# A change to a kernel

A Trainium2 kernel in raw Bass. Each change is traced through the code before it is run; then its result is given, and at the end why.

## The inputs

From the reference program:

~~~python
D_MODEL = 1024
BATCH = 1
SEQ = 512
DEPTH = 1
DEC_BATCH = 8
DEC_SEQ = 1
PAST_LEN = 4096
PAGE_SIZE = 128
D_RNN = D_MODEL
RG_BLOCKS = 16
RG_BW = D_RNN // RG_BLOCKS
CONV_W = 4
RG_C = 8.0
GLA_HEADS = 4
GLA_DK = D_MODEL // 2
GLA_DV = D_MODEL
GLA_DKH = GLA_DK // GLA_HEADS
GLA_DVH = GLA_DV // GLA_HEADS
GLA_RANK = 16
GLA_TAU = 16.0
GLA_CHUNK = 64
N_GROUPS = 4
EXP_PER_GROUP = 8
N_EXPERTS = N_GROUPS * EXP_PER_GROUP
D_EXPERT = 512
TOP_K = 2
MOE_BLOCK = 128
ALPHA = (2.0 * DEPTH) ** 0.25
BETA = (8.0 * DEPTH) ** -0.25
LN_EPS = 1e-5
RMS_EPS = 1e-6
N_IN = 2 * D_RNN + 2 * GLA_DK + 2 * GLA_DV + GLA_RANK + 2 * D_MODEL
kernel_name = 'hawk_gla_hiermoe_deepnorm_adaln_step'
F32 = jnp.float32
~~~

The reference program's inputs, by name, type and shape:

~~~text
x_prompt: float32 [1, 512, 1024]
x_sample: float32 [8, 1, 1024]
state_conv: float32 [1, 8, 3, 1024]
state_rglru: float32 [1, 8, 1024]
state_gla: float32 [1, 8, 4, 128, 256]
c_prompt: float32 [1, 1024]
c_sample: float32 [8, 1024]
w_mod: float32 [1, 1024, 6144]
b_mod: float32 [1, 6144]
w_in: float32 [1, 1024, 7184]
b_in: float32 [1, 7184]
conv_w: float32 [1, 4, 1024]
conv_b: float32 [1, 1024]
rg_wa: float32 [1, 16, 64, 64]
rg_ba: float32 [1, 1024]
rg_wx: float32 [1, 16, 64, 64]
rg_bx: float32 [1, 1024]
rg_lambda: float32 [1, 1024]
gla_wa2: float32 [1, 16, 512]
gla_ba: float32 [1, 512]
gla_norm_g: float32 [1, 256]
p_a: float32 [1, 1024, 1024]
p_b: float32 [1, 1024, 1024]
w_o: float32 [1, 1024, 1024]
ln1_g: float32 [1, 1024]
ln1_b: float32 [1, 1024]
w_grp: float32 [1, 1024, 4]
b_grp: float32 [1, 4]
w_exp: float32 [1, 1024, 32]
b_exp: float32 [1, 32]
we_gate: float32 [1, 32, 1024, 512]
we_up: float32 [1, 32, 1024, 512]
we_down: float32 [1, 32, 512, 1024]
ln2_g: float32 [1, 1024]
ln2_b: float32 [1, 1024]
~~~

## The kernel

This version passes the check below. Parts that the changes do not touch are left out, as marked.

~~~python
from contextlib import ExitStack
import concourse.bass as bass
from concourse import mybir
F32 = mybir.dt.float32
I32 = mybir.dt.int32
ACT = mybir.ActivationFunctionType
ALU = mybir.AluOpType
AX = mybir.AxisListType.X
P = 128
D = 1024
KD = D // P
T = 512
NS = 8
NT = T + NS
HALF = NT // 2
TILES = 5
ORDER = (4, 0, 1, 2, 3)
# ... lines 18 to 22 left out
CH = 64
NCH = T // CH
RANK = 16
TAU = 16.0
NG = 4
EPG = 8
NE = NG * EPG
DE = 512
CAP = 32
QT = P // CAP
QD = D // QT
SLOTS = 3
SLOT_KEYS = SLOTS + 1
PAIRS = 2 * NT
# ... lines 37 to 43 stand in the diff
LN_EPS = 1e-5
RMS_EPS = 1e-6
BIG = 1e30
MAX = 3.4e38
WT = KD * 512
# ... lines 49 to 56 left out
R_BIN = 49
R_MISC = 56
# ... lines 59 to 106 left out
def ring_plan():
    last, turns, plan = {}, {}, []
    for t in range(len(WTILES)):
        s = ring_slot(t)
        turns[s] = turns.get(s, 0) + 1
        plan.append((s, last.get(s), turns[s]))
        last[s] = t
    return plan
RING = ring_plan()
def build(nc, t, outs):
# ... lines 117 to 121 left out
    with ExitStack() as ctx:
        def sem(name):
            return ctx.enter_context(nc.semaphore(name))
        MEM = 53100
        mem = ctx.enter_context(nc.sbuf_tensor("mem", [P, MEM], F32))
        ps = ctx.enter_context(nc.psum_tensor("ps", [P, 8, 512], F32))
        def area(at, *shape):
            n = 1
            for s in shape:
                n *= s
            v = mem[:, at:at + n]
            if len(shape) == 2:
                v = v.rearrange("p (a b) -> p a b", b=shape[1])
            if len(shape) == 3:
                v = v.rearrange("p (a b c) -> p a b c", b=shape[1], c=shape[2])
            return v
# ... lines 138 to 141 left out
        TB = B + 8320
# ... lines 143 to 170 left out
        GE = 6 * WT + KD * NT
# ... lines 172 to 177 left out
        lnp = area(GE, 2, D)
        H0 = GE + 2 * D
        bc = area(H0, 3, D)
        hf = [area(H0 + 3072 + 1024 * j, D) for j in range(2)]
        hfT = [area(H0 + 5120 + 1024 * j, KD, P) for j in range(2)]
        lt = area(H0 + 7168, D)
        assert H0 + 8192 <= Z0
        U = 9 * WT
        X0 = Z0 + 4160
        x_tok = area(X0, TILES, D)
# ... lines 188 to 201 left out
        def keep(*shape):
            n = 1
            for s in shape:
                n *= s
            v = area(small[0], *shape)
            small[0] += n
            assert small[0] <= MEM, small[0]
            return v
        ident = keep(P)
        ones = keep(P)
        upper = keep(P)
# ... lines 213 to 215 left out
        cs = keep(KD, 9)
        modT = keep(16, 9)
        alpha_w = keep(KD, RANK)
        route_w = keep(KD, NG + NE)
        route_b = keep(NG + NE)
        lam = keep(6, 8)
        rl = keep(KD, 11)
        hl = keep(KD, 9)
        tmp8 = keep(4, 8)
        ela = keep(HEADS, NS)
# ... lines 226 to 232 stand in the diff
        wa2 = area(2 * WT + 2048, 512)
        al = area(2 * WT + 2560, NT)
        scan_mask = area(2 * WT + 3080, NT)
        v_samp = keep(D)
        g2s = v_samp
        q_base = keep(1)
        rt = [TB]
        def rtmp(*shape):
            n = 1
            for s in shape:
                n *= s
            v = area(rt[0], *shape)
            rt[0] += n
            assert rt[0] <= TB + 2944, rt[0] - TB
            return v
# ... lines 248 to 254 stand in the diff
        ml = rtmp(TILES, NE)
        e_eq = rtmp(TILES, NE)
# ... lines 257 to 264 stand in the diff
        plan_i = rtmp(6).bitcast(I32)
# ... lines 266 to 280 stand in the diff
        gidx = [area(U + 5512 + j, 1).bitcast(I32) for j in range(2)]
        sidx = [area(U + 5514 + j, 1).bitcast(I32) for j in range(2)]
        plan = area(U + 5516, 3 * NBLK + 4).bitcast(I32)
        BLK_KEY, LD_EXPERT, LD_AFTER = (k * NBLK for k in range(3))
# ... lines 285 to 291 stand in the diff
        w_in_slot = [sem(f"w_in_slot{s}") for s in range(3)]
        w_used = sem("w_used")
        rows_clear = sem("rows_clear")
        pack_in = sem("pack_in")
# ... lines 296 to 306 left out
        dve_step = sem("dve_step")
        xn_ready = sem("xn_ready")
        rstd_q = sem("rstd_q")
        rstd_a = sem("rstd_a")
# ... lines 311 to 368 left out
        ge_a = sem("ge_a")
        m_ready = sem("m_ready")
# ... lines 371 to 374 left out
        blocks_ready = sem("blocks_ready")
# ... lines 376 to 379 left out
        xg_in = pair("xg_in")
# ... lines 381 to 405 left out
        def rows(i):
            return P if i < 4 else NS
        def slot_banks(job):
            s = 2 * (INDEX[job] % 3)
            return ps[:, s:s + 2, :]
        def two_halves(job):
            return slot_banks(job)[:, :, 0:HALF]
        def halves(v):
            return v.rearrange("p (h n) -> p h n", h=2)
        def await_job(eng, job):
# ... lines 416 to 421 stand in the diff
            for i in range(4):
                sp.dma_start(x_tok[:, i, :], t["x_prompt"][0, i * P:(i + 1) * P, :]).then_inc(x_in[i], 16)
            sp.dma_start(x_tok[0:NS, 4, :], t["x_sample"].rearrange("b o d -> (b o) d")).then_inc(x_in[4], 16)
            for k in range(KD):
                sp.dma_start(early_w[k], t["w_mod"][0, k * P:(k + 1) * P, 0:EARLY]).then_inc(early_in[k], 16)
            def load_tile(n):
                name, col = WTILES[n]
                s, before, _ = RING[n]
                if before is not None:
                    sp.wait_ge(w_used, before + 1)
# ... lines 432 to 443 left out
            sp.dma_start(route_w[:, :, 0:NG], t["w_grp"][0].rearrange("(p k) n -> p k n", p=P)).then_inc(small_in, 16)
            sp.dma_start(route_w[:, :, NG:NG + NE], t["w_exp"][0].rearrange("(p k) n -> p k n", p=P)).then_inc(small_in, 16)
            sp.dma_start(route_b[:, 0:NG], t["b_grp"][0:1, :].to_broadcast([P, NG])).then_inc(small_in, 16)
            sp.dma_start(route_b[:, NG:NG + NE], t["b_exp"][0:1, :].to_broadcast([P, NE])).then_inc(small_in, 16)
# ... lines 448 to 457 left out
            sp.dma_start(bias_v, t["b_in"][0:1, 3 * D:4 * D].to_broadcast([P, D])).then_inc(bias_in, 16)
# ... lines 459 to 470 left out
            sp.dma_start(vs_dram, v_samp[0:NS, :]).then_inc(vs_out, 16)
            load_tile(MOD_TILES + 9)
            def load_v(b):
                sp.dma_start(vb.rearrange("p h w -> p (h w)"), vs_dram[b:b + 1, :].to_broadcast([P, D])).then_inc(vb_in, 16)
# ... lines 475 to 498 left out
            for v, name in enumerate(("ln1_g", "ln1_b")):
                sp.dma_start(lnp[:, v, :], t[name][0:1, :].to_broadcast([P, D])).then_inc(lnp_in, 16)
# ... lines 501 to 512 left out
            def store_hf(p):
                i = ORDER[p]
                sp.wait_ge(hf_ready, p + 1)
                sp.dma_start(hf_dram[i * P:i * P + rows(i), :], hf[p % 2][0:rows(i), :]).then_inc(hf_out[p % 2], 16)
            sp.wait_ge(job_done, INDEX[("pb", 7)] + 1)
            sp.dma_start(mod_s[0:NS].rearrange("p v d -> p (v d)"), mod_dram[0:NS, 2 * D:5 * D]).then_inc(mod_back, 16)
# ... lines 519 to 528 left out
            sp.wait_ge(job_done, INDEX[("wo", ORDER[4])] + 1)
# ... lines 530 to 532 left out
            load_expert(1, 2, 1)
            sp.wait_ge(out_sem, 16 * 4)
            load_expert(2, 0, 2)
            sp.wait_ge(job_done, INDEX[("lg", ORDER[4])] + 1)
            for j in range(2):
                sp.wait_ge(hf_out[j], 16 * (3 - j))
            load_expert(2, 1, 2)
            sp.wait_ge(blocks_ready, 1)
            for j in range(2):
                sp.wait_ge(xg_in[j], 16)
            load_expert(2, 2, 2)
            sp.wait_ge(started, 1)
            n = sp.value_load(plan[0:1, N_LD:N_LD + 1], min_val=0, max_val=NE)
            with sp.Fori(1, NE // SLOTS + 1) as i:
                for j in range(SLOTS):
                    with sp.If(n > i * SLOTS + j):
                        e = sp.value_load(plan[0:1, bass.ds(i * SLOTS + (j + LD_EXPERT), 1)], min_val=0, max_val=NE - 1)
                        after = sp.value_load(plan[0:1, bass.ds(i * SLOTS + (j + LD_AFTER), 1)], min_val=0, max_val=NBLK)
                        for m in range(3):
                            if m != 1:
                                sp.wait_ge(gu_done if m == 0 else dn_done, after + 2)
                                sp.sem_inc(sp_turns, 1)
                            sp.wait_ge(we_in[3 * j + m], i * 16)
# ... lines 556 to 561 stand in the diff
                sp.sem_inc(sp_turns, 1)
            for i in LAST_ORDER:
                r = rows(i)
                sp.dma_start(yp[i][0:r], pair_dram[2 * P * i:2 * P * i + 2 * r, :].rearrange("(p k) d -> p k d", k=2))\
                  .then_inc(yp_in[i], 16)
            for p, i in enumerate(LAST_ORDER):
                sp.wait_ge(y_out_ready, p + 1)
                r = rows(i)
# ... lines 570 to 573 left out
            for j in range(2):
                sp.wait_ge(st_out[j], 16 * (NS // 2))
        @block.gpsimd
        def _(pool):
            steps = [0]
            def link(ins):
                steps[0] += 1
                ins.then_inc(pool_step, 1)
# ... lines 582 to 587 stand in the diff
            link(pool.affine_select(out=ident[:], in_=ident[:], compare_op=ALU.not_equal, fill=1.0, base=0,
                               pattern=[[-1, P]], channel_multiplier=1))
            link(pool.affine_select(out=upper[:], in_=ones[:], compare_op=ALU.is_ge, fill=0.0, base=-1,
                               pattern=[[1, P]], channel_multiplier=-1))
            link(pool.affine_select(out=sel8[0:9, :], in_=ones[0:9, :], compare_op=ALU.is_ge, fill=0.0, base=-8,
                               pattern=[[0, P]], channel_multiplier=1))
            for q in range(2):
                m = maskT[64 * q:64 * q + 64, :]
                link(pool.affine_select(out=m, in_=m, compare_op=ALU.is_ge, fill=0.0, base=0,
                                   pattern=[[1, CH]], channel_multiplier=-1))
# ... lines 598 to 613 left out
            pool.wait_ge(yb_ready, 2 * TILES)
            ii = iota_i.bitcast(I32)
            link(pool.iota(ii[:, 0:NG], pattern=[[1, NG]], base=-99, channel_multiplier=0))
# ... lines 617 to 627 stand in the diff
            link(pool.iota(ii[:, 0:10], pattern=[[SLOTS, 10]], base=SLOTS, channel_multiplier=0))
# ... lines 629 to 641 stand in the diff
            pool.sem_inc(gu_done, 2)
            pool.sem_inc(dn_done, 2)
            pool.sem_inc(started, 1)
# ... lines 645 to 650 left out
            def gather(j):
                pool.sem_inc(pool_turns, 1)
                pool.indirect_dma_start(xg[j], None, hf_dram.rearrange("t (q d) -> (t q) d", q=QT),
                                        bass.IndirectOffsetOnAxis(ap=gidx[j][:, 0:1], axis=0),
                                        bounds_check=QT * NT - 1, oob_is_err=False).then_inc(xg_in[j], 16)
            for j in range(2):
                pool.tensor_copy(gidx[j], idx[:, j, 0:1]).then_inc(gidx_copied, 1)
                pool.wait_ge(gidx_copied, j + 1)
                gather(j)
            pool.dma_start(g2b, mod_dram[8:9, 5 * D:6 * D].to_broadcast([P, D])).then_inc(g2_in, 16)
            pool.wait_ge(out_sem, 16 * 4)
            pool.dma_start(g2s[0:NS, :], mod_dram[0:NS, 5 * D:6 * D]).then_inc(g2_in, 16)
            for j, name in enumerate(("ln2_g", "ln2_b")):
                pool.dma_start(ln2[:, j, :], t[name][0:1, :].to_broadcast([P, D])).then_inc(moved[j], 16)
            pool.wait_ge(blocks_ready, 1)
# ... lines 666 to 668 left out
            def scatter(i, j):
# ... lines 670 to 674 left out
                pool.indirect_dma_start(
                    pair_dram.rearrange("t (q d) -> (t q) d", q=QT),
                    bass.IndirectOffsetOnAxis(ap=sidx[j][:, 0:1], axis=0),
                    yb[j], None, bounds_check=QT * PAIRS - 1, oob_is_err=False).then_inc(moved[j], 16)
# ... lines 679 to 697 left out
        def _(sc):
            steps = [0]
            def link(ins):
                steps[0] += 1
                ins.then_inc(act_step, 1)
                sc.wait_ge(act_step, steps[0])
# ... lines 704 to 717 left out
            def root_x(n, a, b):
                sc.wait_ge(rstd_q, n + 1)
                sc.activation(xmv[:, a:b, 2], xmv[:, a:b, 1], ACT.Sqrt).then_inc(rstd_a, 1)
# ... lines 721 to 737 left out
            for i in range(TILES):
# ... lines 739 to 742 left out
                sc.activation(hT[:, :, i * P:i * P + rows(i)], v, ACT.Copy).then_inc(freed(("xt", i)), 1)
            sc.wait_ge(early_done, 1)
            for g in range(2):
                sc.activation(mod_sb[0:9, g * 512:(g + 1) * 512], ps[32 * g:32 * g + 9, 6, :], ACT.Copy).then_inc(mod_ready, 1)
            sc.wait_ge(modT_ready, 1)
            sc.wait_ge(slot_free[INDEX[("xt", 4)] % 3], INDEX[("xt", 4)] // 3 + 1)
            for k in range(0, KD, 2):
                sc.activation(hT[:, k, 0:T], hT[:, k, 0:T], ACT.Identity, bias=modT[:, k, 8:9],
                              scale=modT[:, 8 + k, 8:9]).then_inc(hT_act, 1)
            sc.wait_ge(lam_q, 1)
            link(sc.activation(lam[:, 2, :], lam[:, 1, :], ACT.Exp))
            sc.activation(lam[:, 3, :], lam[:, 2, :], ACT.Ln, bias=1.0).then_inc(lam_a, 1)
            def sqrt_step(c):
                sc.wait_ge(th_ready, c + 1)
                sc.activation(rg["sq"][c % 2], rg["th"][c % 2], ACT.Sqrt).then_inc(sqrt_ready, 1)
            for g in range(2):
                for c in range(4 * g, 4 * g + 4):
                    await_job(sc, ("rx", c))
                    link(sc.activation(halves(A[:, c, :]), two_halves(("rx", c)), ACT.Identity,
                                       bias=fp[:, c, R_BIN:R_BIN + 1]))
# ... lines 763 to 768 left out
                for c in range(4 * g, 4 * g + 4):
                    await_job(sc, ("ry", c))
                    link(sc.activation(halves(O[:, c, :]), two_halves(("ry", c)), ACT.Gelu_apprx_tanh,
                                       bias=fp[:, c, R_BIN + 1:R_BIN + 2]))
# ... lines 773 to 780 left out
                    for name, job, row in (("r", "ra", R_BA), ("i", "ri", R_BX)):
                        await_job(sc, (job, c))
                        link(sc.activation(halves(rg[name][c % 2]), two_halves((job, c)), ACT.Sigmoid,
                                           bias=fp[:, c, row:row + 1]))
                        sc.sem_inc(freed((job, c)), 1)
                    sc.activation(rg["a"][c % 2], rg["r"][c % 2], ACT.Exp, scale=lam[:, 5, c:c + 1]).then_inc(gates_ready, 1)
                    sc.activation(rg["th"][c % 2], rg["r"][c % 2], ACT.Tanh, scale=lam[:, 4, c:c + 1]).then_inc(gates_ready, 1)
# ... lines 788 to 790 left out
            for c in range(8):
                await_job(sc, ("qk", c))
                sc.activation(halves(Q[:, c, :]), two_halves(("qk", c)), ACT.Identity,
                              bias=fp[:, c, R_BIN + 2:R_BIN + 3]).then_inc(freed(("qk", c)), 1)
            await_job(sc, ("al", 0))
            link(sc.activation(halves(al[0:RANK, :]), two_halves(("al", 0))[0:RANK], ACT.Identity,
                               bias=fp[0:RANK, 6, R_MISC:R_MISC + 1]))
# ... lines 798 to 800 left out
            for c in range(HEADS):
                await_job(sc, ("la", c))
                sc.activation(halves(L[:, c, :]), two_halves(("la", c)), ACT.Identity,
                              bias=fp[:, c, R_MISC:R_MISC + 1]).then_inc(freed(("la", c)), 1)
            sc.wait_ge(nabs_ready, 1)
            link(sc.activation(EX[:], EX[:], ACT.Exp))
            sc.activation(EX[:], EX[:], ACT.Ln, bias=1.0).then_inc(log_ready, 1)
            sc.wait_ge(bcum_ready, 1)
            sc.activation(L[:], EX[:], ACT.Exp, scale=1.0 / TAU).then_inc(e1_ready, 1)
            sc.activation(K2[:], EX[:], ACT.Exp, scale=-1.0 / TAU).then_inc(e1_ready, 1)
            sc.wait_ge(dexp_q, 1)
            sc.activation(EX[:, :, 0:T], EX[:, :, 0:T], ACT.Exp, scale=1.0 / TAU).then_inc(e2_ready, 1)
# ... lines 813 to 822 left out
            for n in range(NCH):
                gate(n)
                sc.wait_ge(o_done, n + 1)
                for h in range(2):
                    link(sc.activation(squared, ps[:, 7, DVH * h:DVH * h + DVH], ACT.Square,
                                       accum_out=ssq[:, 2 * n + h:2 * n + h + 1]))
                sc.activation(o_tok[:, n, :], ps[:, 7, :], ACT.Copy).then_inc(o_copied, 1)
# ... lines 830 to 833 left out
            sc.activation(rstd, ssq, ACT.Sqrt).then_inc(rms_ready, 1)
# ... lines 835 to 840 left out
            def merge_gate(job, c):
                dst, row = (Z, 5) if job == "ga" else (Q, 6)
                await_job(sc, (job, c))
                link(sc.activation(halves(dst[:, c, :]), two_halves((job, c)), ACT.Sigmoid,
                                   bias=fp[:, c, R_BIN + row:R_BIN + row + 1]))
                sc.sem_inc(freed((job, c)), 1)
# ... lines 847 to 862 left out
            for k, (job, m) in enumerate((("rlT", 11), ("hlT", 9))):
                await_job(sc, (job, 0))
                link(sc.activation(outrow[k][0:m, :].rearrange("p (h n) -> p h n", h=2), slot_banks((job, 0))[0:m], ACT.Copy))
                sc.sem_inc(freed((job, 0)), 1)
# ... lines 867 to 869 left out
            for g in range(4):
                ins = sc.activation(lt[0:NS, g * 256:(g + 1) * 256], slot_banks(("wo", 4))[32 * g:32 * g + NS, 0, 0:256], ACT.Copy)
                if g < 3:
                    ins.then_inc(mix_ready, 1)
                else:
# ... lines 875 to 884 stand in the diff
                v = slot_banks(("ht", i)).rearrange("p h (k n) -> p (h k) n", k=4)[:, :, 0:rows(i)]
                link(sc.activation(hfT[p % 2][:, :, 0:rows(i)], v, ACT.Copy))
                sc.sem_inc(freed(("ht", i)), 1)
                sc.sem_inc(hfT_ready, 1)
            sc.wait_ge(ge_q, 1)
            sc.activation(g_e[:], g_e[:], ACT.Exp).then_inc(ge_a, 1)
            sc.wait_ge(ge_q, 2)
            sc.activation(g_m[:, 6, :], g_m[:, 5, :], ACT.Exp).then_inc(ge_a, 1)
            sc.wait_ge(blocks_ready, 1)
# ... lines 894 to 901 left out
            def two_blocks(i):
                for j in range(2):
                    with sc.If(n > i * 2 + j):
                        sc.wait_ge(gu_done, i * 2 + (j + 3))
                        sc.wait_ge(act_ready[j], i + 1)
                        sc.activation(sg[j][64:128, :], ps[0:64, 2 + j, 0:QD], ACT.Silu).then_inc(sg_ready[j], 1)
# ... lines 908 to 912 left out
                        sc.activation(acT[j].rearrange("p c h s -> p (c h s)"), ps[:, 6 + j, 0:P], ACT.Copy)\
                          .then_inc(acT_ready[j], 1)
            with sc.Fori(0, NBLK // 2 // RUN) as run:
# ... lines 916 to 921 stand in the diff
                if p:
                    for k in range(2):
                        sc.activation(share[p][k][0:r, 0:r], ident[0:r, 0:r], ACT.Copy, scale=wpair[0:r, i, k:k + 1])\
                          .then_inc(share_ready, 1)
            for p, i in enumerate(LAST_ORDER):
                r = rows(i)
                sc.wait_ge(fin_q, p + 1)
                sc.activation(fmv[0:r, i, 2:3], fmv[0:r, i, 1:2], ACT.Sqrt).then_inc(fin_a, 1)
        @block.vector
        def _(v):
            steps = [0]
            def link(ins):
                steps[0] += 1
# ... lines 935 to 946 stand in the diff
                link(v.reciprocal(mv[0:r, 3:4], mv[0:r, 2:3]))
            def x_stats(i):
                r = rows(i)
                v.wait_ge(x_in[i], 16)
                for h in range(2):
                    link(v.bn_stats(stats[0:r, h, :], x_tok[0:r, i, 512 * h:512 * h + 512]))
                link(v.bn_aggr(xmv[0:r, i, 0:2], stats[0:r].rearrange("p a b -> p (a b)")))
                link(v.tensor_scalar_add(xmv[0:r, i, 1:2], xmv[0:r, i, 1:2], LN_EPS))
# ... lines 955 to 964 left out
            v.sem_inc(rstd_q, 1)
            x_stats(2)
            v.wait_ge(rstd_a, 1)
# ... lines 968 to 972 left out
            v.sem_inc(rstd_q, 1)
            v.wait_ge(rstd_a, 2)
# ... lines 975 to 978 left out
            for g in range(2, 4):
                v.tensor_copy(mod_sb[0:9, g * 512:(g + 1) * 512], ps[32 * g:32 * g + 9, 6, :]).then_inc(mod_ready, 1)
# ... lines 981 to 1166 left out
            def modvec(k, i):
                if k == 3:
                    return g2b if i < 4 else g2s[0:NS, :]
                return bc[:, k, :] if i < 4 else mod_s[0:NS, k, :]
            def add_route_bias(i):
                r = rows(i)
                await_job(v, ("lg", i))
                if i == 4:
                    v.wait_ge(iotas, 1)
                link(v.tensor_tensor(LG[0:r, i, :], slot_banks(("lg", i))[0:r, 0, 0:NG + NE], route_b[0:r, :], ALU.add))
                v.sem_inc(freed(("lg", i)), 1)
            v.wait_ge(lnp_in, 32)
            for p, i in enumerate(ORDER):
# ... lines 1180 to 1182 left out
                x = x_tok[0:r, i, :]
                if i == 4:
                    v.wait_ge(mix_ready, 4)
                    link(v.tensor_tensor(u, u, modvec(0, i), ALU.mult))
                else:
                    await_job(v, ("wo", i))
                    link(v.tensor_tensor(uh, slot_banks(("wo", i))[0:r], modvec(0, i).rearrange("p (h n) -> p h n", h=2),
                                         ALU.mult))
# ... lines 1191 to 1207 stand in the diff
                v.sem_inc(hf_ready, 1)
            add_route_bias(ORDER[3])
            add_route_bias(ORDER[4])
            v.wait_ge(iotas, 1)
            GL = LG[:, :, 0:NG]
            EL = LG[:, :, NG:NG + NE].rearrange("p t (g e) -> p t g e", g=NG)
            bro = lambda a, n: a.unsqueeze(2).to_broadcast([P, TILES, n])
            j4b = j4.unsqueeze(1).to_broadcast([P, TILES, NG])
            j32b = j32.unsqueeze(1).to_broadcast([P, TILES, NE])
            def first_of(eq, jb, low, oh, n):
# ... lines 1218 to 1284 stand in the diff
            link(v.tensor_tensor_scan(cnt[:, 4, :], ones[:, 0:NE], cnt[:, 3, :], 0.0, ALU.mult, ALU.add))
            for into, value, limit, weight in (
# ... lines 1287 to 1313 stand in the diff
                v.wait_ge(dn_done, i * 2 + (j + 3))
                v.wait_ge(moved[j], i * 16 + 16)
                v.tensor_copy(yb[j], ps[:, 4 + j, 0:QD]).then_inc(y_ready[j], 1)
            def two_blocks(i):
                for j in range(2):
                    with v.If(n > i * 2 + j):
                        v.wait_ge(sg_ready[j], i + 1)
                        v.wait_ge(tr_done[j], i + 1)
                        v.tensor_tensor(act[j][0:64, :], sg[j][64:128, :], ps[64:128, 2 + j, 0:QD], ALU.mult)\
# ... lines 1323 to 1334 left out
            for k in range(2):
                v.tensor_scalar_mul(share[0][k], ident, wpair[:, LAST_ORDER[0], k:k + 1]).then_inc(first_share, 1)
            v.wait_ge(g2_in, 32)
            def blend(p):
# ... lines 1339 to 1350 left out
                v.tensor_scalar_add(fmv[0:r, i, 1:2], fmv[0:r, i, 1:2], LN_EPS).then_inc(fin_q, 1)
# ... lines 1352 to 1363 left out
        def _(pe):
# ... lines 1365 to 1372 left out
            def weight_tile():
                s, _, turn = RING[tiles[0]]
# ... lines 1375 to 1446 left out
            def last_of_tile(job):
                pe.wait_ge(job_done, INDEX[job] + 1)
# ... lines 1449 to 1490 left out
            for g in range(2):
# ... lines 1492 to 1498 left out
                for j in range(2 * g, 2 * g + 2):
                    out = start(("v", j))
                    for i in range(2):
                        at = (2 * (j % 2) + i) * P
# ... lines 1503 to 1613 left out
            for p, i in enumerate(ORDER):
                r = rows(i)
                out = start(("wo", i))
                if i == 4:
                    for k in range(KD):
                        for g in range(4):
                            ins = pe.matmul(out[32 * g:32 * g + NS, 0, 0:256], Z[:, k, T:NT],
# ... lines 1621 to 1625 left out
                                        start=(k == 0), stop=(k == KD - 1))
                    if h == 0 and p >= 2:
                        logits(p - 2)
# ... lines 1629 to 1651 stand in the diff
            for k in range(3):
                ins = pe.matmul(out[0:1, 0, k * NBLK:(k + 1) * NBLK], plan_f[:, k:k + 1], ident[:, 0:NBLK],
                                start=True, stop=True)
            done(ins)
            def transpose_rows(j):
                pe.sem_inc(pe_turns, 1)
                for c in range(2):
                    ins = pe.transpose(ps[:, j, c * P:(c + 1) * P], xg[j][:, c * P:(c + 1) * P], ident[:])
                ins.then_inc(xt_done[j], 1)
            def gate_up(j, slot):
                for k in range(KD):
                    for q in range(QT):
                        w = ring[UNITS[slot][q // 2]]
                        ins = pe.matmul(ps[CAP * q:CAP * q + CAP, 2 + j, 0:QD], xT[j][:, k, :],
                                        w[:, k, (q % 2) * QD:(q % 2 + 1) * QD], start=(k == 0), stop=(k == KD - 1))
                ins.then_inc(gu_done, 1)
            def down(j, slot):
                wd = ring[UNITS[slot][2]].rearrange("p (h c a) n -> p h c (a n)", h=2, c=2)
                for k in range(4):
                    for q in range(QT):
# ... lines 1672 to 1681 stand in the diff
                pe.reg_mov(keys[j], pe.value_load(plan[0:1, bass.ds(b + BLK_KEY, 1)], min_val=SLOT_KEYS, max_val=SLOT_KEYS * NE))
            def key_of(j):
                return pe.snap(keys[j], min_val=SLOT_KEYS, max_val=SLOT_KEYS * NE)
# ... lines 1685 to 1693 left out
            def start_block(i, j):
# ... lines 1695 to 1703 left out
                pe.wait_ge(xg_in[1 - j], i * 16 + 16 * (1 + j))
# ... lines 1705 to 1715 left out
            def two_blocks(i):
                for j in range(2):
                    with pe.If(n > i * 2 + j):
# ... lines 1719 to 1721 left out
                        elif not isinstance(i, int):
                            finish(i - 1, 1)
                        load_key(i * 2 + (j + 1), 1 - j)
# ... lines 1725 to 1735 stand in the diff
            with pe.If(last[0] > last[1]):
                finish(last[0] - 1, 0)
            for p, i in enumerate(LAST_ORDER):
                r = rows(i)
# ... lines 1740 to 1768 left out
~~~

## The check

Each version is built for the chip and then run in the instruction-level simulator with its race detector on. The run must end, and the outputs must be finite and agree with the reference within bounds. A version can fail by a data race, a semaphore race, a deadlock, NaN or inf, wrong values, a read of memory that it has not written, or a refusal by the build. The simulator fills memory that was never written with NaN and refuses most reads of bytes that still belong to an earlier tile. The race detector takes semaphore waits and drains, with what follows from them, as order. Queue order serves between TensorE's matmuls and transposes, except in the row-tile case below; on another engine it does not order a compute instruction's write after an earlier compute instruction's read, whatever the distance. It also counts as data races, when nothing orders them, two engines on one PSUM bank and 32-partition quadrant, reads included; two matmuls from different row tiles of one tiling mode into one bank and quadrant; and two Pool instructions in which different Q7 cores both read or both write the same 16 partitions, the cores being counted from each operand's start partition. A wait on an engine's compute instruction covers its earlier compute instructions. Most reads of SBUF or PSUM bytes last written under another tensor's name are refused, padding included.

## Change 1, to the kernel above

~~~diff
--- before.py
+++ after.py
@@ -37,7 +37,6 @@
 NBLK = 64
 TW = NBLK + 4
 RUN = 4
-SPLITS = 17
 OOB = 1 << 18
 UNITS = ((0, 3, 4), (1, 2, 6), (7, 8, 5))
 ALPHA = 2.0 ** 0.25
@@ -226,7 +225,9 @@
         dec = keep(HEADS, NCH)
         bt = keep(HEADS, NCH)
         stats = keep(2, 6)
-        mv = keep(4)
+        mv = keep(5)
+        eps = keep(1)
+        q_no = keep(1)
         wpair = keep(TILES, 2)
         fmv = keep(TILES, 4)
         xmv = fmv
@@ -248,7 +249,6 @@
         LG = rtmp(TILES, NG + NE)
         j4 = rtmp(NG)
         j32 = rtmp(NE)
-        m64 = rtmp(SPLITS)
         g_eq = rtmp(TILES, NG)
         g_e = rtmp(TILES, NG)
         g_m = rtmp(12, TILES)
@@ -257,8 +257,9 @@
         OH = rtmp(TILES, 2, NE)
         M = rtmp(TILES, NE)
         rank = rtmp(TILES, NE)
-        before = rtmp(TILES + 1, NE)
+        earlier = rtmp(4, NE)
         cnt = rtmp(5, NE)
+        cnt_i = rtmp(NE).bitcast(I32)
         hits = rtmp(NE)
         plan_f = rtmp(4)
         load_no = rtmp(1)
@@ -266,15 +267,14 @@
         row = rtmp(3)
         turns = rtmp(10)
         place_no = rtmp(CAP)
-        place = rtmp(TILES, 2)
-        block_no = rtmp(TILES, 2)
-        names = rtmp(2, TILES, 2)
-        prod = area(rt[0], TILES, 2, NE)
-        many = rtmp(NE, SPLITS)
-        r1 = rtmp(TILES, 2)
-        b1 = rtmp(TILES, 2)
-        q1 = rtmp(TILES, 2)
-        ge = rtmp(TILES * 2, SPLITS - 1)
+        at = rtmp(TILES, 2)
+        at_i = rtmp(TILES, 2).bitcast(I32)
+        place = rtmp(TILES, 2).bitcast(I32)
+        block_no = rtmp(TILES, 2).bitcast(I32)
+        names = rtmp(TILES, 2)
+        prod = rtmp(TILES, 2, NE)
+        g_low = rtmp(TILES, NG)
+        row_i = rtmp(NBLK).bitcast(I32)
         blk_f = rtmp(NBLK)
         iota_i = rtmp(64)
         idx = area(U + 5376, TW, 2).bitcast(I32)
@@ -285,7 +285,7 @@
         N_BLK, N_LD, N_EVEN, N_ODD = (3 * NBLK + k for k in range(4))
         place_oh = area(U, 2 * TILES, CAP)
         block_oh = area(U + 320, 2 * TILES, NBLK)
-        named = area(U + 960, 2 * TILES, NBLK, 2)
+        named = area(U + 960, 2 * TILES, NBLK)
         outrow = [area(TB + 2944, D), v_samp]
         job_done = sem("job_done")
         slot_free = [sem(f"slot_free{s}") for s in range(3)]
@@ -416,6 +416,7 @@
             eng.wait_ge(job_done, INDEX[job] + 1)
         def freed(job):
             return slot_free[INDEX[job] % 3]
+        beats = []
         block = ctx.enter_context(nc.Block())
         @block.sync
         def _(sp):
@@ -556,6 +557,7 @@
                             load_expert(j, m, e)
             for s in range(3 * SLOTS):
                 sp.wait_ge(we_in[s], 16)
+            sp.wait_ge(blocks_ready, 2)
             for j, at in ((0, N_EVEN), (1, N_ODD)):
                 m = sp.value_load(plan[0:1, at:at + 1], min_val=0, max_val=NBLK // 2)
                 sp.wait_ge(moved[j], m * 16 + 16)
@@ -582,6 +584,7 @@
                 pool.wait_ge(pool_step, steps[0])
             link(pool.memset(packrows[0:ROWS, :], 0.0))
             pool.sem_inc(rows_clear, 1)
+            link(pool.memset(eps[:], LN_EPS))
             link(pool.memset(ident[:], 0.0))
             link(pool.memset(ones[:], 1.0))
             link(pool.memset(maskT[:], 1.0))
@@ -617,11 +620,10 @@
             link(pool.tensor_copy(j4[:], ii[:, 0:NG]))
             link(pool.iota(ii[:, 0:NE], pattern=[[1, NE]], base=-99, channel_multiplier=0))
             link(pool.tensor_copy(j32[:], ii[:, 0:NE]))
-            link(pool.iota(ii[:, 0:SPLITS], pattern=[[CAP, SPLITS]], base=0, channel_multiplier=0))
-            link(pool.tensor_copy(m64[:], ii[:, 0:SPLITS]))
             link(pool.iota(ii[:, 0:NBLK], pattern=[[1, NBLK]], base=0, channel_multiplier=0))
             link(pool.tensor_copy(blk_f[:], ii[:, 0:NBLK]))
-            link(pool.iota(ii[:, 0:CAP], pattern=[[1, CAP]], base=0, channel_multiplier=0))
+            link(pool.iota(ii[:, 0:CAP].rearrange("p (a b) -> p a b", b=4), pattern=[[1, CAP // 4], [CAP // 4, 4]], base=0,
+                           channel_multiplier=0))
             link(pool.tensor_copy(place_no[:], ii[:, 0:CAP]))
             link(pool.iota(ii[:, 0:3], pattern=[[-1, 3]], base=0, channel_multiplier=1))
             link(pool.tensor_copy(row[:], ii[:, 0:3]))
@@ -629,13 +631,11 @@
             link(pool.tensor_copy(turns[:], ii[:, 0:10]))
             for q in range(QT):
                 link(pool.memset(q_base[CAP * q:CAP * q + CAP, :], float(QT * OOB + q)))
+                link(pool.memset(q_no[CAP * q:CAP * q + CAP, :], float(q)))
             for k in range(2):
-                link(pool.iota(ii[:, 0:TILES], pattern=[[P, TILES]], base=-OOB, channel_multiplier=1))
-                link(pool.tensor_copy(names[:, 0, :, k], ii[:, 0:TILES]))
                 link(pool.iota(ii[:, 0:TILES], pattern=[[2 * P, TILES]], base=k - OOB, channel_multiplier=2))
-                link(pool.tensor_copy(names[:, 1, :, k], ii[:, 0:TILES]))
+                link(pool.tensor_copy(names[:, :, k], ii[:, 0:TILES]))
             link(pool.memset(LG[:, 4, :], 0.0))
-            link(pool.memset(before[:, 0, :], 0.0))
             pool.sem_inc(iotas, 1)
             for s in STARTS_AT_ONE:
                 pool.sem_inc(s, 1)
@@ -875,10 +875,14 @@
                     link(ins)
             sc.sem_inc(mix_ready, 1)
             sc.sem_inc(freed(("wo", 4)), 1)
+            def root_rows(x, r, n):
+                sc.wait_ge(rstd_q, n)
+                link(sc.activation(ps[0:r, 6:8, :], x.rearrange("t (h n) -> t h n", h=2), ACT.Square, bias=mv[0:r, 1:2],
+                                   accum_out=mv[0:r, 4:5]))
+                sc.activation(mv[0:r, 2:3], mv[0:r, 4:5], ACT.Sqrt, bias=eps[0:r, :], scale=1.0 / D).then_inc(rstd_a, 1)
             for p, i in enumerate(ORDER):
-                for k in range(2):
-                    sc.wait_ge(rstd_q, 2 + 2 * p + k + 1)
-                    sc.activation(mv[0:rows(i), 2:3], mv[0:rows(i), 1:2], ACT.Sqrt).then_inc(rstd_a, 1)
+                root_rows(lt[0:rows(i), :], rows(i), 3 + 2 * p)
+                root_rows(x_tok[0:rows(i), i, :], rows(i), 4 + 2 * p)
                 await_job(sc, ("ht", i))
                 if p >= 2:
                     await_job(sc, ("lg", ORDER[p - 2]))
@@ -916,6 +920,7 @@
                 with sc.If(n > run * (2 * RUN)):
                     with sc.Fori(0, RUN) as step:
                         two_blocks(run * RUN + step)
+            sc.wait_ge(blocks_ready, 2)
             sc.wait_ge(yp_in[LAST_ORDER[0]], 16)
             for p, i in enumerate(LAST_ORDER):
                 r = rows(i)
@@ -935,12 +940,12 @@
                 ins.then_inc(dve_step, 1)
                 v.wait_ge(dve_step, steps[0])
             roots = [2]
-            def layer_variance(x, r, ask):
-                link(v.bn_stats(stats[0:r, 0, :], x[:, 0:512]))
-                link(v.bn_stats(stats[0:r, 1, :], x[:, 512:1024]))
-                link(v.bn_aggr(mv[0:r, 0:2], stats[0:r].rearrange("p a b -> p (a b)")))
-                link(v.tensor_scalar_add(mv[0:r, 1:2], mv[0:r, 1:2], LN_EPS))
-                v.sem_inc(ask, 1)
+            def beat(now=True):
+                if now:
+                    beats.append(steps[0])
+            def ask_root(r):
+                link(v.tensor_scalar_mul(mv[0:r, 1:2], mv[0:r, 0:1], -1.0 / D))
+                v.sem_inc(rstd_q, 1)
             def layer_rstd(r, answer):
                 roots[0] += 1
                 v.wait_ge(answer, roots[0])
@@ -1191,17 +1196,22 @@
                     v.sem_inc(freed(("wo", i)), 1)
                 if p >= 2:
                     add_route_bias(ORDER[p - 2])
-                link(v.scalar_tensor_tensor(u, x, ALPHA, u, ALU.mult, ALU.add))
-                layer_variance(u, r, rstd_q)
-                link(v.scalar_tensor_tensor(u, u, mv[0:r, 0:1], lnp[0:r, 0, :], ALU.subtract, ALU.mult))
-                layer_rstd(r, rstd_a)
-                link(v.scalar_tensor_tensor(x, u, mv[0:r, 3:4], lnp[0:r, 1, :], ALU.mult, ALU.add))
-                layer_variance(x, r, rstd_q)
-                link(v.scalar_tensor_tensor(u, x, mv[0:r, 0:1], modvec(2, i), ALU.subtract, ALU.mult))
-                layer_rstd(r, rstd_a)
                 if p >= 2:
                     v.wait_ge(hf_out[p % 2], 16 * (p // 2))
                     await_job(v, ("ht", ORDER[p - 2]))
+                w = hf[p % 2][0:r, :]
+                link(v.scalar_tensor_tensor(u, x, ALPHA, u, ALU.mult, ALU.add, accum_out=mv[0:r, 0:1]))
+                beat(p == 4)
+                ask_root(r)
+                link(v.scalar_tensor_tensor(w, u, mv[0:r, 1:2], lnp[0:r, 0, :], ALU.add, ALU.mult))
+                beat(p == 4)
+                layer_rstd(r, rstd_a)
+                link(v.scalar_tensor_tensor(x, w, mv[0:r, 3:4], lnp[0:r, 1, :], ALU.mult, ALU.add, accum_out=mv[0:r, 0:1]))
+                beat(p == 4)
+                ask_root(r)
+                link(v.scalar_tensor_tensor(u, x, mv[0:r, 1:2], modvec(2, i), ALU.add, ALU.mult))
+                beat(p == 4)
+                layer_rstd(r, rstd_a)
                 h = hf[p % 2][0:r, :].rearrange("t (k p) -> t p k", k=KD)
                 by_k = lambda a: a.rearrange("t (p k) -> t p k", k=KD)
                 link(v.scalar_tensor_tensor(h, by_k(u), mv[0:r, 3:4], by_k(modvec(1, i)), ALU.mult, ALU.add))
@@ -1218,67 +1228,59 @@
                 link(v.tensor_tensor(eq, eq, jb, ALU.mult))
                 link(v.tensor_reduce(low, eq, AX, ALU.min))
                 link(v.tensor_tensor(oh, jb, bro(low, n), ALU.is_equal))
+            flat = lambda a: a.rearrange("p t k -> p (t k)")
+            wide = lambda a, m: flat(a).unsqueeze(2).to_broadcast([P, 2 * TILES, m])
+            chain_beats = len(beats)
             link(v.tensor_reduce(g_m[:, 0, :], GL, AX, ALU.max))
             link(v.tensor_tensor(g_e[:], GL, bro(g_m[:, 0, :], NG), ALU.subtract))
             v.sem_inc(ge_q, 1)
             link(v.tensor_tensor(g_eq[:], GL, bro(g_m[:, 0, :], NG), ALU.is_equal))
-            link(v.tensor_tensor(g_eq[:], g_eq[:], j4b, ALU.mult))
-            link(v.tensor_reduce(g_m[:, 1, :], g_eq[:], AX, ALU.min))
-            link(v.tensor_tensor(g_eq[:], j4b, bro(g_m[:, 1, :], NG), ALU.is_equal))
-            v.wait_ge(ge_a, 1)
-            link(v.tensor_reduce(g_m[:, 2, :], g_e[:], AX, ALU.add))
-            link(v.reciprocal(g_m[:, 2, :], g_m[:, 2, :]))
-            mlg = ml.rearrange("p t (g e) -> p t g e", g=NG)
-            for i in range(TILES):
-                gb = g_eq[:, i, :].unsqueeze(2).to_broadcast([P, NG, EPG])
-                link(v.tensor_tensor(mlg[:, i], EL[:, i], gb, ALU.mult))
-                link(v.tensor_scalar(e_eq[:, i, :].rearrange("p (g e) -> p g e", g=NG), gb, -1.0, BIG, ALU.add, ALU.mult))
-            link(v.tensor_tensor(ml[:], ml[:], e_eq[:], ALU.add))
+            first_of(g_eq[:], j4b, g_m[:, 1, :], g_eq[:], NG)
+            beat()
+            link(v.tensor_scalar(g_low[:], g_eq[:], -1.0, BIG, ALU.add, ALU.mult))
+            link(v.tensor_tensor(ml.rearrange("p t (g e) -> p t g e", g=NG), EL,
+                                 g_low.unsqueeze(3).to_broadcast([P, TILES, NG, EPG]), ALU.add))
             for k in range(2):
                 link(v.tensor_reduce(g_m[:, 3 + k, :], ml[:], AX, ALU.max))
                 link(v.tensor_tensor(e_eq[:], ml[:], bro(g_m[:, 3 + k, :], NE), ALU.is_equal))
+                beat()
                 first_of(e_eq[:], j32b, g_m[:, 7, :], OH[:, :, k, :], NE)
+                beat()
                 if k == 0:
                     link(v.scalar_tensor_tensor(ml[:], OH[:, :, 0, :], -3.0 * BIG, ml[:], ALU.mult, ALU.add))
+            link(v.tensor_tensor(M[:], OH[:, :, 0, :], OH[:, :, 1, :], ALU.add))
+            v.sem_inc(m_ready, 1)
+            link(v.tensor_copy(earlier[:, 0, :], M[:, 0, :]))
+            for i in range(1, 4):
+                link(v.tensor_tensor(earlier[:, i, :], earlier[:, i - 1, :], M[:, i, :], ALU.add))
+            v.sem_inc(m_ready, 1)
             link(v.tensor_tensor(g_m[:, 5, :], g_m[:, 4, :], g_m[:, 3, :], ALU.subtract))
             v.sem_inc(ge_q, 1)
-            link(v.tensor_tensor(M[:], OH[:, :, 0, :], OH[:, :, 1, :], ALU.add))
-            v.sem_inc(m_ready, 1)
-            v.wait_ge(ge_a, 2)
-            link(v.tensor_scalar_add(g_m[:, 8, :], g_m[:, 6, :], 1.0))
-            link(v.reciprocal(g_m[:, 8, :], g_m[:, 8, :]))
-            link(v.tensor_tensor(wpair[:, :, 0], g_m[:, 8, :], g_m[:, 2, :], ALU.mult))
-            link(v.tensor_tensor(wpair[:, :, 1], wpair[:, :, 0], g_m[:, 6, :], ALU.mult))
+            link(v.tensor_scalar(idx[:, NBLK:TW, :], blk_f[:, 0:2 * (TW - NBLK)].rearrange("p (b c) -> p b c", c=2),
+                                 0.0, q_base[:, 0:1], ALU.mult, ALU.add))
             await_job(v, ("rk", 0))
-            rk = slot_banks(("rk", 0))[:, :, 0:TILES * NE].rearrange("p h (t e) -> p h t e", e=NE)
-            for i in range(TILES):
-                link(v.tensor_tensor(before[:, i + 1, :], before[:, i, :], rk[:, 1, i, :], ALU.add))
-            link(v.tensor_tensor(rank[:], rk[:, 0], before[:, 0:TILES, :], ALU.add))
-            cb = before[:, TILES, :].unsqueeze(2).to_broadcast([P, NE, SPLITS])
-            link(v.tensor_tensor(many[:], cb, m64.unsqueeze(1).to_broadcast([P, NE, SPLITS]), ALU.is_gt))
-            link(v.tensor_reduce(cnt[:, 0, :], many[:], AX, ALU.add))
+            rk = slot_banks(("rk", 0))[:, 0, 0:TILES * NE].rearrange("p (t e) -> p t e", e=NE)
+            link(v.tensor_scalar_add(cnt_i[:], slot_banks(("rk", 0))[:, 1, 0:NE], float(CAP - 1)))
+            link(v.tensor_single_scalar(cnt_i[:], cnt_i[:], 5, ALU.logical_shift_right))
+            link(v.tensor_copy(cnt[:, 0, :], cnt_i[:]))
             link(v.tensor_tensor_scan(cnt[:, 1, :], ones[:, 0:NE], cnt[:, 0, :], 0.0, ALU.mult, ALU.add))
+            beat()
             link(v.tensor_tensor(cnt[:, 2, :], cnt[:, 1, :], cnt[:, 0, :], ALU.subtract))
-            for k in range(2):
-                link(v.tensor_tensor(prod[:, :, k, :], OH[:, :, k, :], rank[:], ALU.mult))
-            link(v.tensor_reduce(r1[:], prod[:], AX, ALU.add))
-            for k in range(2):
-                link(v.tensor_tensor(prod[:, :, k, :], OH[:, :, k, :],
-                                     cnt[:, 2, :].unsqueeze(1).to_broadcast([P, TILES, NE]), ALU.mult))
-            link(v.tensor_reduce(b1[:], prod[:], AX, ALU.add))
-            flat = lambda a: a.rearrange("p t k -> p (t k)")
-            wide = lambda a, m: flat(a).unsqueeze(2).to_broadcast([P, 2 * TILES, m])
-            link(v.tensor_tensor(ge[:], wide(r1, SPLITS - 1),
-                                 m64[:, 1:SPLITS].unsqueeze(1).to_broadcast([P, 2 * TILES, SPLITS - 1]), ALU.is_ge))
-            link(v.tensor_reduce(flat(q1), ge[:], AX, ALU.add))
-            link(v.scalar_tensor_tensor(place[:], q1[:], -float(CAP), r1[:], ALU.mult, ALU.add))
-            link(v.tensor_tensor(block_no[:], b1[:], q1[:], ALU.add))
+            link(v.scalar_tensor_tensor(rank[:], cnt[:, 2, :].unsqueeze(1).to_broadcast([P, TILES, NE]), float(CAP), rk,
+                                        ALU.mult, ALU.add))
+            link(v.tensor_tensor(prod[:], OH[:], rank.unsqueeze(2).to_broadcast([P, TILES, 2, NE]), ALU.mult))
+            beat()
+            link(v.tensor_reduce(at[:], prod[:], AX, ALU.add))
+            link(v.tensor_copy(at_i[:], at[:]))
+            link(v.tensor_single_scalar(block_no[:], at_i[:], 5, ALU.logical_shift_right))
+            link(v.tensor_single_scalar(place[:], at_i[:], CAP - 1, ALU.bitwise_and))
+            beat()
+            link(v.tensor_tensor(block_oh[:], wide(block_no, NBLK), blk_f.unsqueeze(1).to_broadcast([P, 2 * TILES, NBLK]),
+                                 ALU.is_equal))
+            beat()
+            link(v.tensor_tensor(named[:], block_oh[:], wide(names, NBLK), ALU.mult))
             link(v.tensor_tensor(place_oh[:], wide(place, CAP), place_no.unsqueeze(1).to_broadcast([P, 2 * TILES, CAP]),
                                  ALU.is_equal))
-            link(v.tensor_tensor(block_oh[:], wide(block_no, NBLK), blk_f.unsqueeze(1).to_broadcast([P, 2 * TILES, NBLK]),
-                                 ALU.is_equal))
-            for m in range(2):
-                link(v.tensor_tensor(named[:, :, :, m], block_oh[:], wide(names[:, m], NBLK), ALU.mult))
             v.sem_inc(named_ready, 1)
             link(v.tensor_scalar_min(cnt[:, 3, :], cnt[:, 0, :], 1.0))
             link(v.tensor_scalar(cnt[:, 3, 0:SLOTS], cnt[:, 0, 0:SLOTS], 0.0, 1.0, ALU.mult, ALU.add))
@@ -1287,27 +1289,33 @@
                     (load_no, cnt[:, 1, :], row[:, 0:1], cnt[:, 3, :]),
                     (plan_f[:, 1:2], cnt[:, 4, :], row[:, 0:1], ones[:, 0:NE]),
                     (plan_f[:, 2:3], cnt[:, 4, :], row[:, 2:3], cnt[:, 0, :])):
-                link(v.scalar_tensor_tensor(hits[:], value, limit, weight, ALU.is_le, ALU.mult))
-                link(v.tensor_reduce(into, hits[:], AX, ALU.add))
+                link(v.scalar_tensor_tensor(hits[:], value, limit, weight, ALU.is_le, ALU.mult, accum_out=into))
             link(v.tensor_scalar_min(plan_f[:, 1:2], plan_f[:, 1:2], float(NE - 1)))
-            link(v.scalar_tensor_tensor(hits[:, 0:10], turns[:], load_no[:, 0:1], ones[:, 0:10], ALU.is_le, ALU.mult))
-            link(v.tensor_reduce(plan_f[:, 0:1], hits[:, 0:10], AX, ALU.add))
+            link(v.scalar_tensor_tensor(hits[:, 0:10], turns[:], load_no[:, 0:1], ones[:, 0:10], ALU.is_le, ALU.mult,
+                                        accum_out=plan_f[:, 0:1]))
             link(v.scalar_tensor_tensor(plan_f[:, 0:1], plan_f[:, 0:1], float(SLOT_KEYS), load_no[:, 0:1], ALU.add, ALU.add))
             v.sem_inc(plan_ready, 1)
             await_job(v, ("table", 0))
-            link(v.tensor_scalar(idx[:, 0:NBLK, :],
-                                 slot_banks(("table", 0))[:, 0, 0:2 * NBLK].rearrange("p (b c) -> p b c", c=2),
-                                 float(QT), q_base[:, 0:1], ALU.mult, ALU.add))
-            link(v.tensor_scalar(idx[:, NBLK:TW, :], blk_f[:, 0:2 * (TW - NBLK)].rearrange("p (b c) -> p b c", c=2),
-                                 0.0, q_base[:, 0:1], ALU.mult, ALU.add))
+            link(v.tensor_scalar(idx[:, 0:NBLK, 1], slot_banks(("table", 0))[:, 0, 0:NBLK], float(QT), q_base[:, 0:1],
+                                 ALU.mult, ALU.add))
+            link(v.tensor_scalar(row_i[:], idx[:, 0:NBLK, 1], 3, 2, ALU.logical_shift_right, ALU.logical_shift_left))
+            link(v.tensor_scalar_add(idx[:, 0:NBLK, 0], row_i[:], q_no[:, 0:1]))
             v.sem_inc(idx_ready, 1)
+            link(v.tensor_copy(plan[0:1, N_BLK:N_BLK + 1], cnt[0:1, 1, NE - 1:NE]))
+            link(v.tensor_copy(plan[0:1, N_LD:N_LD + 1], cnt[0:1, 4, NE - 1:NE]))
             await_job(v, ("plan", 0))
             link(v.tensor_copy(plan[0:1, 0:3 * NBLK], slot_banks(("plan", 0))[0:1, 0, 0:3 * NBLK]))
-            link(v.tensor_copy(plan[0:1, N_BLK:N_BLK + 1], cnt[0:1, 1, NE - 1:NE]))
-            link(v.tensor_copy(plan[0:1, N_LD:N_LD + 1], cnt[0:1, 4, NE - 1:NE]))
+            v.sem_inc(blocks_ready, 1)
             for k in range(2):
                 link(v.tensor_scalar_add(plan_i[0:1, k:k + 1], plan[0:1, N_BLK:N_BLK + 1], 1 - k))
             link(v.tensor_single_scalar(plan[0:1, N_EVEN:N_EVEN + 2], plan_i[0:1, 0:2], 1, ALU.logical_shift_right))
+            v.wait_ge(ge_a, 2)
+            link(v.tensor_reduce(g_m[:, 2, :], g_e[:], AX, ALU.add))
+            link(v.reciprocal(g_m[:, 2, :], g_m[:, 2, :]))
+            link(v.tensor_scalar_add(g_m[:, 8, :], g_m[:, 6, :], 1.0))
+            link(v.reciprocal(g_m[:, 8, :], g_m[:, 8, :]))
+            link(v.tensor_tensor(wpair[:, :, 0], g_m[:, 8, :], g_m[:, 2, :], ALU.mult))
+            link(v.tensor_tensor(wpair[:, :, 1], wpair[:, :, 0], g_m[:, 6, :], ALU.mult))
             v.sem_inc(blocks_ready, 1)
             n = v.value_load(plan[0:1, N_BLK:N_BLK + 1], min_val=0, max_val=NBLK)
             def take_result(i, j):
@@ -1629,23 +1637,39 @@
                 done(ins)
                 if p >= 1:
                     turn_hf(p - 1)
+            def idle_turns(job, count):
+                for _ in range(count):
+                    pe.matmul(slot_banks(job)[:, 1, 0:P], ident[:], ident[:], start=True, stop=True)
+            def turn_until(job, first, last, count):
+                for step in beats[first:last]:
+                    pe.wait_ge(dve_step, step)
+                    idle_turns(job, count)
             logits(3)
+            idle_turns(("lg", ORDER[3]), 4)
+            turn_until(("lg", ORDER[3]), 0, 4, 4)
             turn_hf(4)
+            idle_turns(("lg", ORDER[3]), 4)
             logits(4)
+            turn_until(("lg", ORDER[4]), 4, 9, 3)
             pe.wait_ge(m_ready, 1)
             out = start(("rk", 0))
-            for h, w in enumerate((upper, ones)):
-                pe.matmul(out[:, h, 0:4 * NE], w[:], M[:, 0:4, :].rearrange("p t e -> p (t e)"), start=True, stop=True)
-                ins = pe.matmul(out[:, h, 4 * NE:5 * NE], w[0:NS, :], M[0:NS, 4, :], start=True, stop=True)
+            group = out[:, 0, 0:TILES * NE]
+            pe.matmul(group[:, 0:4 * NE], upper[:], M[:, 0:4, :].rearrange("p t e -> p (t e)"), start=True, stop=False,
+                      skip_group_check=True)
+            pe.matmul(group[:, 4 * NE:5 * NE], upper[0:NS, :], M[0:NS, 4, :], start=False, stop=False, skip_group_check=True)
+            pe.matmul(out[:, 1, 0:NE], ones[0:NS, :], M[0:NS, 4, :], start=True, stop=False)
+            pe.wait_ge(m_ready, 2)
+            pe.matmul(group[:, NE:5 * NE], ones[:], earlier.rearrange("p t e -> p (t e)"), start=False, stop=True,
+                      skip_group_check=True)
+            ins = pe.matmul(out[:, 1, 0:NE], ones[:], earlier[:, 3, :], start=False, stop=True)
             done(ins)
+            turn_until(("lg", ORDER[4]), 9, 13, 3)
             pe.wait_ge(named_ready, 1)
             out = start(("table", 0))
             for n in range(2 * TILES):
                 r = rows(n // 2)
-                for q in range(QT):
-                    ins = pe.matmul(out[CAP * q:CAP * q + CAP, 0, 0:2 * NBLK], place_oh[0:r, n, :],
-                                    named[0:r, n].rearrange("p b c -> p (b c)"),
-                                    start=(n == 0), stop=(n == 2 * TILES - 1))
+                ins = pe.matmul(out[:, 0, 0:NBLK], place_oh[0:r, n, :].unsqueeze(1).to_broadcast([r, QT, CAP]), named[0:r, n, :],
+                                start=(n == 0), stop=(n == 2 * TILES - 1))
             done(ins)
             pe.wait_ge(plan_ready, 1)
             out = start(("plan", 0))
@@ -1672,10 +1696,9 @@
                         ins = pe.matmul(ps[CAP * q:CAP * q + CAP, 4 + j, 0:QD], acT[j][:, k % 2, k // 2, :],
                                         wd[:, k // 2, k % 2, q * QD:(q + 1) * QD], start=(k == 0), stop=(k == 3))
                 ins.then_inc(dn_done, 1)
+            idle_turns(("plan", 0), 8)
             pe.wait_ge(started, 1)
             pe.wait_ge(blocks_ready, 1)
-            pe.wait_ge(xg_in[0], 16)
-            transpose_rows(0)
             n = pe.value_load(plan[0:1, N_BLK:N_BLK + 1], min_val=0, max_val=NBLK)
             keys = [pe.alloc_register(f"block_key{j}") for j in range(2)]
             def load_key(b, j):
@@ -1725,11 +1748,14 @@
                         turn_act(i, j)
             pe.reg_mov(keys[1], SLOT_KEYS)
             load_key(0, 0)
+            pe.wait_ge(xg_in[0], 16)
+            transpose_rows(0)
             two_blocks(0)
             with pe.Fori(0, NBLK // 2 // RUN) as run:
                 with pe.If(n > run * (2 * RUN) + 2):
                     with pe.Fori(0, RUN) as step:
                         two_blocks(run * RUN + step + 1)
+            pe.wait_ge(blocks_ready, 2)
             last = [pe.value_load(plan[0:1, at:at + 1], min_val=0, max_val=NBLK // 2) for at in (N_EVEN, N_ODD)]
             with pe.If(last[0] == last[1]):
                 finish(last[1] - 1, 1)
~~~

### Trace

1. The diff, in order.
   - Constants: `SPLITS` goes.
   - Kept area: `mv` grows to 5; `eps` and `q_no` are new.
   - Scratch: `rtmp` loses `m64`, `before`, `many` and others; it gains `earlier`, `cnt_i`, `at`, `at_i`, `g_low` and `row_i`. `named` halves.
   - SP: waits `blocks_ready` 2 before reading `N_EVEN`/`N_ODD`.
   - Pool: `eps` and `q_no` memsets, permuted `place_no`, one set of `names`.
   - ACT: `root_rows` squares into PSUM banks 6 and 7 with `accum_out`; ACT waits `blocks_ready` 2 before the shares.
   - DVE: layer norm by `accum_out`, `hf` as scratch, integer shifts, two increments of `blocks_ready`, gate weights moved last.
   - PE: idle matmuls paced by `beats`, regrouped `rk` and `table`, first transpose moved.

2. Scratch size. LG 180, j4 4, j32 32, g_eq and g_e 40, g_m 60, ml and e_eq 320, OH 320, M and rank 320, earlier 128, cnt 160, cnt_i 32, hits 32, plan_f to turns 24, place_no 32, five small tiles of 10 give 50, prod 320, g_low 20, row_i, blk_f and iota_i 192. The total is 2266 words against 2944. The kept area grows by 3 words; its start is left out.

3. Layer norm handshake. Two earlier `rstd_q` increments are DVE's, which `root_x` waits for, so p = 0 waits 3 and 4, p = 2 waits 7 and 8, p = 4 waits 11 and 12. DVE's `roots` starts at 2 and matches. Can ACT's `bias=mv[0:r, 1:2]` be overwritten while read? The next `ask_root` follows `layer_rstd`, which waits for the Sqrt behind the Square. While ACT reads `lt`, DVE only reads it and writes `hf`. Closed.

4. Banks 6 and 7. Job slots are `2 * (INDEX % 3)` plus one, hence banks 0 to 5. Idle matmuls write half 1 of a job slot while DVE reads half 0, a different bank. The block phase reaches 6 and 7 only after `blocks_ready`, which follows the last root. No conflict in the printed lines. `eps` is written by Pool before `ident`, which PE needs for the transposes that ACT awaits.

5. The `hf` write now comes earlier. For p = 2 the waits are `hf_out[0]` 16 and job `ht` of p = 0; for p = 4, 32 and `ht` of p = 2. The hoisted waits precede the first write of `w`. `add_route_bias(ORDER[p - 2])` already awaits a later PE job, so no cycle arises.

6. Beats. At p = 4 four are taken (0 to 3); the choice adds one plus two per k (4 to 8); scan, prod, place and block_oh give 9 to 12. PE uses 0:4, 4:9 and 9:13. Could PE wait for DVE while DVE waits for PE? The first range needs only `wo`, `ht` 3 and `lg` 2, all issued before. The second follows `logits(4)`, the third follows `done` of `rk`. No deadlock.

7. `rk`. The first matmul starts the bank, clearing all four quadrants; the second, without start, lands on clear bits and overwrites columns 128 to 159; `earlier` then adds into columns 32 to 159. The Trainium skill's PSUM page states that behaviour. Bank 1 gets the total count. Count 33 gives (33+31)>>5 = 2 blocks. Correct.

8. Index values. Pair 7 with q = 1: scatter row 29; 29>>3<<2 = 12, plus 1 is 13, token 3 quarter 1. An empty place gives 1048576+q for scatter and 524288+q for gather, both beyond their bounds. `place_no[c] = c//4 + 8*(c%4)` is a permutation of 0 to 31, shared by gather and scatter. Values stay below 2^24.

9. `blocks_ready` now has two meanings. Its first increment follows the `plan` copy. After it DVE still runs `plan_i`, then `v.wait_ge(ge_a, 2)`, `tensor_reduce(g_m[:, 2, :], g_e[:], ...)`, two reciprocals and the two `wpair` products. `g_e`, `g_m` and `plan_i` are `rtmp` tiles at TB and above. Before the change all of these ended before the only increment. Who takes that memory after value 1?

10. SP's unchanged lines: `sp.wait_ge(blocks_ready, 1)`, both `xg_in` waits of 16, then `load_expert(2, 2, 2)`. By `UNITS[2] = (7, 8, 5)` the third part of slot 2 is unit 5. With WT = 4096 and units at multiples of WT (U = 9*WT stands just after nine), unit 5 is words 20480 to 24575.

11. Where is TB? `TB = B + 8320`, and 8320 is two arrays of KD*NT = 4160. B's line is left out, but `outrow` ends at TB + 2944 + 1024 = B + 12288, exactly three units past B. `GE = 6 * WT + KD * NT` leaves another 4160-word array at 6*WT, and `al` and `scan_mask` end in unit 2 at 2*WT + 3600. B = 3*WT fits both neighbours exactly, giving TB = 20608 and an end at 24576, the end of unit 5.

12. Does the wait pattern agree? The load of unit 8 waits for `lg` of the last tile and `hf_out`, and `hf` at H0 + 3072 = 33856 does lie in unit 8 (32768 to 36863). The load of unit 5 has a constant expert number, 2, so it needs no plan value; a `blocks_ready` wait protects memory. The scratch in unit 5 is what it protected.

13. Is anything else ordering the load after DVE's tail? `xg_in` comes from Pool's gathers, which need `idx_ready`, earlier still than the first increment. SP's `blocks_ready` 2 wait stands much later, after all expert loads. `load_expert`'s body is left out; the printed wait in front of it is value 1. With `g_e` at TB + 236 = 20844 and `g_m` at TB + 256, the DMA writes bytes that DVE is still reading and writing.

14. Others that wait for value 1: PE and Pool read `N_BLK`, written before, and PE waits 2 before `N_EVEN`; ACT waits 2 before `wpair`. Those close. Operand forms such as the repeated `place_oh` as stationary and `accum_out` on `scalar_tensor_tensor` have no printed precedent, and the Trainium skill does not say they are refused.

15. Weighing: arithmetic, handshakes, beats and PSUM groups hold. The expert load into unit 5 against the gate weights' scratch is unordered on every schedule, and the race detector should name it before any wrong weight shows. The remaining doubt is the left-out line for B and the accumulator forms. The forecast is a data race.

Verdict before the run: it fails with a data race (chance of passing: 17 in 100).

### Result

The version was refused by the build.

~~~text
AssertionError: matmul: the stationary operand (lhsT) lowers to [[53100, 128], [0, 4], [1, 32]], which must be a [K, M] pattern with exactly one free dimension (got 3 dims including the partition dim); slice or rearrange lhsT so its free dims merge (the compiler back end: "RHS AP can only have one free dimension")
  line 1792, in kernel: build(nc, t, outs)
  line 1371, in build: @block.tensor
  line 1671, in _: ins = pe.matmul(out[:, 0, 0:NBLK], place_oh[0:r, n, :].unsqueeze(1).to_broadcast([r, QT, CAP]), named[0:r, n, :],
~~~

## Trying a fix

The message says that `lhsT` lowers to `[[53100, 128], [0, 4], [1, 32]]`. The 53100 is the row of `mem`; `[0, 4]` is the QT repeat of `place_oh[0:r, n, :].unsqueeze(1).to_broadcast([r, QT, CAP])`. A zero step cannot merge with `[1, 32]`, so two free dimensions remain where one is allowed. The change's single `table` matmul brought this in.

The repair must store all 128 columns. Widening `place_no` to P does that and keeps one matmul per n; restoring the q loop would undo it. `place_oh` then ends at U + 1280. With `named` formed in place over `block_oh`, all ends at U + 1920, within the former U + 2240. The other printed stationaries merge.

SP's wait of steps 9 to 13, likely a hidden race, is raised to 2.

~~~diff
--- before.py
+++ after.py
@@ -267,5 +267,5 @@
         row = rtmp(3)
         turns = rtmp(10)
-        place_no = rtmp(CAP)
+        place_no = rtmp(P)
         at = rtmp(TILES, 2)
         at_i = rtmp(TILES, 2).bitcast(I32)
@@ -284,7 +284,7 @@
         BLK_KEY, LD_EXPERT, LD_AFTER = (k * NBLK for k in range(3))
         N_BLK, N_LD, N_EVEN, N_ODD = (3 * NBLK + k for k in range(4))
-        place_oh = area(U, 2 * TILES, CAP)
-        block_oh = area(U + 320, 2 * TILES, NBLK)
-        named = area(U + 960, 2 * TILES, NBLK)
+        place_oh = area(U, 2 * TILES, P)
+        block_oh = area(U + 1280, 2 * TILES, NBLK)
+        named = block_oh
         outrow = [area(TB + 2944, D), v_samp]
         job_done = sem("job_done")
@@ -539,5 +539,5 @@
                 sp.wait_ge(hf_out[j], 16 * (3 - j))
             load_expert(2, 1, 2)
-            sp.wait_ge(blocks_ready, 1)
+            sp.wait_ge(blocks_ready, 2)
             for j in range(2):
                 sp.wait_ge(xg_in[j], 16)
@@ -625,5 +625,6 @@
             link(pool.iota(ii[:, 0:CAP].rearrange("p (a b) -> p a b", b=4), pattern=[[1, CAP // 4], [CAP // 4, 4]], base=0,
                            channel_multiplier=0))
-            link(pool.tensor_copy(place_no[:], ii[:, 0:CAP]))
+            for q in range(QT):
+                link(pool.tensor_copy(place_no[:, CAP * q:CAP * q + CAP], ii[:, 0:CAP]))
             link(pool.iota(ii[:, 0:3], pattern=[[-1, 3]], base=0, channel_multiplier=1))
             link(pool.tensor_copy(row[:], ii[:, 0:3]))
@@ -1280,5 +1281,5 @@
             beat()
             link(v.tensor_tensor(named[:], block_oh[:], wide(names, NBLK), ALU.mult))
-            link(v.tensor_tensor(place_oh[:], wide(place, CAP), place_no.unsqueeze(1).to_broadcast([P, 2 * TILES, CAP]),
+            link(v.tensor_tensor(place_oh[:], wide(place, P), place_no.unsqueeze(1).to_broadcast([P, 2 * TILES, P]),
                                  ALU.is_equal))
             v.sem_inc(named_ready, 1)
@@ -1669,5 +1670,5 @@
             for n in range(2 * TILES):
                 r = rows(n // 2)
-                ins = pe.matmul(out[:, 0, 0:NBLK], place_oh[0:r, n, :].unsqueeze(1).to_broadcast([r, QT, CAP]), named[0:r, n, :],
+                ins = pe.matmul(out[:, 0, 0:NBLK], place_oh[0:r, n, :], named[0:r, n, :],
                                 start=(n == 0), stop=(n == 2 * TILES - 1))
             done(ins)
~~~

The stationary operand now lowers to `r` partitions by 128 unit-step columns, and each quadrant of the output still receives the same 32 places. Scratch grows by 96 words to 2362 of 2944. DVE's link count is unchanged, so `beats` hold. SP's wait for 2 needs only DVE, ACT and PE work that precedes the expert loads. What remains is the untried accumulator, integer-shift and regrouped PSUM forms, which the refusal may have hidden, and the layout in left-out lines. Chance of passing: 62 in 100.

The patched version passed the check.

The run confirms the one-free-dimension operand. It tested neither SP's wait nor the shared `named` area alone; the first rests on left-out B. The wait delays unit 5's load behind the gate weights, giving up that overlap. "must store all 128 columns" is too strong: plain 32-column operands built before. "needs only DVE, ACT and PE work" omits Pool's `iotas`. The patch cures the refusal and was not run on a chip.

## Why change 1 failed

The rule that decides the case comes from the build's message: a matmul's stationary operand is a `[K, M]` pattern with exactly one free dimension. Two dimensions of more than one element merge only if the outer step equals the inner step times the inner count. Before the change, the loop over `q` passed plain `place_oh[0:r, n, :]`, one contiguous run, four times per `n`, so no repeat stood in the pattern.

On a chip. The build refuses this version, so no program exists and nothing reaches a chip.

The trace in hindsight. Step 14 went wrong. It saw "the repeated `place_oh` as stationary" and passed on, taking the lack of a known refusal as reassurance. The pattern was never written out as step and count. The printed code gave a hint: other stationary operands, such as `upper[:]` and `acT[j][:, k % 2, k // 2, :]`, have a single free dimension, and the removed loop used `place_oh` without a repeat. Step 15 then ranked a race above a refusal, although a refusal comes before any run.

Steps 9 to 13 argue a second fault, the load into unit 5 after `blocks_ready` 1. The patched version has SP wait for 2 there, so its pass does not show whether value 1 would have raced. The base of `TB` was inferred in step 11: the overlap is likely, not shown.

To carry over. When a change feeds a matmul's stationary operand through `to_broadcast` or another added dimension, write out its step and count pairs: outside the DoubleRow modes, after merging, exactly one free dimension may remain, and a repeat of step 0 in front of a contiguous run does not merge.
